# A change to a kernel

A Trainium2 kernel in Tile. Each change is traced through the code before it is run; then its result is given, and at the end why.

## The inputs

From the reference program:

~~~python
D_MODEL = 1024
BATCH = 1
SEQ = 512
DEPTH = 2
HEAD_DIM = 64
A_HEADS = 6
A_PATTERNS = ((128, 1), (512, 4), (2048, 16))
B_HEADS = 5
B_QK_DIM = 32
B_V_DIM = 64
C_HEADS = 5
C_Q_RANK = 192
C_KV_RANK = 128
C_NOPE_DIM = 64
C_ROPE_DIM = 32
C_V_DIM = 64
C_ROPE_THETA = 10000.0
ROPE_THETA = 500000.0
ROPE_FRACTION = 4
IN_COLS = (A_HEADS * HEAD_DIM, A_HEADS * HEAD_DIM, A_HEADS * HEAD_DIM,
           B_HEADS * 2 * B_QK_DIM, B_HEADS * 2 * B_QK_DIM, B_HEADS * B_V_DIM,
           C_Q_RANK, C_KV_RANK, C_ROPE_DIM)
IN_WIDTH = sum(IN_COLS)
MIX_WIDTH = A_HEADS * HEAD_DIM + B_HEADS * B_V_DIM + C_HEADS * C_V_DIM
N_EXPERTS = 16
CAPACITY_FACTOR = 2
EXPERT_FF = 1408
Q_BLOCK = 128
NORM_EPS = 1e-6
SUBLN_EPS = 1e-5
NEG_INF = -1e30
kernel_name = 'hybrid_dilated_diff_mla_ec_encoder'
_drawn_inputs = setup_inputs
def setup_inputs(seed: int = 0) -> dict:
    key = jax.random.key(seed)
    ks = jax.random.split(key, 24)
    f32 = jnp.float32
    def nrm(k, shape, fan_in):
        return jax.random.normal(k, shape, f32) * (fan_in ** -0.5)
    def gain(k, shape):
        return 1.0 + 0.02 * jax.random.normal(k, shape, f32)
    x = jax.random.normal(ks[0], (BATCH, SEQ, D_MODEL), f32)
    offsets = jax.random.randint(ks[1], (BATCH, 1), 0, 1024)
    positions = (jnp.arange(SEQ, dtype=jnp.int32)[None, :] + offsets).astype(jnp.int32)
    return {
        'x': x,
        'positions': positions,
        'attn_norm_g': gain(ks[2], (DEPTH, D_MODEL)),
        'w_in': nrm(ks[3], (DEPTH, D_MODEL, IN_WIDTH), D_MODEL),
        'lam_q1': 0.1 * jax.random.normal(ks[4], (DEPTH, B_QK_DIM), f32),
        'lam_k1': 0.1 * jax.random.normal(ks[5], (DEPTH, B_QK_DIM), f32),
        'lam_q2': 0.1 * jax.random.normal(ks[6], (DEPTH, B_QK_DIM), f32),
        'lam_k2': 0.1 * jax.random.normal(ks[7], (DEPTH, B_QK_DIM), f32),
        'diff_subln_g': gain(ks[8], (DEPTH, B_V_DIM)),
        'mla_q_norm_g': gain(ks[9], (DEPTH, C_Q_RANK)),
        'mla_w_uq': nrm(ks[10], (DEPTH, C_Q_RANK, C_HEADS * (C_NOPE_DIM + C_ROPE_DIM)), C_Q_RANK),
        'mla_kv_norm_g': gain(ks[11], (DEPTH, C_KV_RANK)),
        'mla_w_ukv': nrm(ks[12], (DEPTH, C_KV_RANK, C_HEADS * (C_NOPE_DIM + C_V_DIM)), C_KV_RANK),
        'dil_out_g': gain(ks[13], (DEPTH, A_HEADS * HEAD_DIM)),
        'mla_out_g': gain(ks[14], (DEPTH, C_HEADS * C_V_DIM)),
        'w_out': nrm(ks[15], (DEPTH, MIX_WIDTH, D_MODEL), MIX_WIDTH),
        'ffn_norm_g': gain(ks[16], (DEPTH, D_MODEL)),
        'w_router': nrm(ks[17], (DEPTH, D_MODEL, N_EXPERTS), D_MODEL),
        'w_gate': nrm(ks[18], (DEPTH, N_EXPERTS, D_MODEL, EXPERT_FF), D_MODEL),
        'w_up': nrm(ks[19], (DEPTH, N_EXPERTS, D_MODEL, EXPERT_FF), D_MODEL),
        'w_down': nrm(ks[20], (DEPTH, N_EXPERTS, EXPERT_FF, D_MODEL), EXPERT_FF),
        'final_norm_g': gain(ks[21], (D_MODEL,)),
    }
def setup_inputs(seed=0):
    import zlib
    import numpy as np
    out = dict(_drawn_inputs(seed))
    spreads = {}
    factors = {'lam_q1': 2.934,
     'lam_q2': 7.34,
     'lam_k2': 3.576,
     'diff_subln_g': 4.299,
     'mla_q_norm_g': 4.434,
     'mla_kv_norm_g': 2.698,
     'dil_out_g': 3.372,
     'mla_out_g': 3.927,
     'ffn_norm_g': 3.528,
     'final_norm_g': 2.776}
    for name, (base, spread) in spreads.items():
        noise = np.random.default_rng([zlib.crc32(name.encode()), seed]).standard_normal(out[name].shape)
        drawn = base * np.exp(spread * noise) if base else spread * noise
        out[name] = __import__('jax').numpy.asarray(drawn.astype(out[name].dtype))
    for name, factor in factors.items():
        out[name] = (out[name] * factor).astype(out[name].dtype)
    return out
~~~

## The kernel

This version passes the check below. Parts that the changes do not touch are left out, as marked.

~~~python
import math
from contextlib import ExitStack
import numpy as np
import concourse.bass as bass
import concourse.tile as tile
from concourse import mybir
from concourse.masks import make_identity
from concourse._compat import with_exitstack
F32 = mybir.dt.float32
F32R = mybir.dt.float32r
I32 = mybir.dt.int32
U32 = mybir.dt.uint32
AF = mybir.ActivationFunctionType
ALU = mybir.AluOpType
AX = mybir.AxisListType
PSUM = bass.MemoryType.PSUM
DRAM = bass.MemoryType.DRAM
P = 128
S = 512
D = 1024
L = 2
NT = S // P
KD = D // P
E = 16
FF = 1408
NJ = FF // P
CAP = 64
SLOT = 3072
RING = 3
EXTRA = 12
SEQ = "xxxxx0xxxx21hxxx"
TLAG = 2
W_AT = [59, 60, 62, 63, 64, 65, 67, 68]
FILL = {n: 2 for n in range(70, 80)}
SPAN = 2 * FF
LAG = 4
FIRST = 256
PB = 9
RB = 24
SA = 64 ** -0.5
SB = 32 ** -0.5
SC = 96 ** -0.5
BIG = 1.0e30
TWO_PI = 6.283185
INV_A = [1.0, 0.193922758102417, 0.03760603070259094, 0.00729266507551074, 0.001414213445968926,
         0.00027424818836152554, 5.3182957344688475e-05, 1.0313385246263351e-05]
INV_B = [1.0, 0.03760603070259094, 0.001414213445968926, 5.3182957344688475e-05]
INV_C = [1.0, 0.5623413324356079, 0.3162277638912201, 0.17782793939113617, 0.10000000149011612,
# ... lines 49 to 51 left out
SHUF_A = [i ^ 8 if i < 16 else i for i in range(32)]
SHUF_B = [i ^ 4 if i < 8 else i for i in range(32)]
SHUF_C = [i ^ 16 for i in range(32)]
PG_Q, PG_KV, PG_MIX, PG_LAM, PG_WR, PG_FFN, PG_N = 0, 2, 3, 11, 139, 267, 275
CN_INV, CN_MIXS, CN_MIXE, CN_BS, CN_REST, CN_N = 0, 1, 17, 81, 86, 89
ORDER = [6, 11, 7, 12, 8, 13, 9, 14, 10, 15, 0, 1, 2, 3, 4, 5]
def twelve_bits(v, n):
    out, rest = [], v
    for _ in range(n):
        m, e = math.frexp(rest)
        piece = math.ldexp(math.floor(m * 4096.0), e - 12)
        out.append(piece)
        rest -= piece
    return out
@with_exitstack
def body(ctx, tc, x_in, pos, w_in, w_uq, w_ukv, w_out, w_gate, w_up, w_down, gatt, gfin, params, consts, band, sel, out):
    nc = tc.nc
    cp = ctx.enter_context(tc.tile_pool(name="cp", bufs=1))
    ring = ctx.enter_context(tc.tile_pool(name="ring", bufs=1, reuse_waits="tile"))
    pp = ctx.enter_context(tc.tile_pool(name="pp", bufs=8, space=PSUM))
    dp = ctx.enter_context(tc.tile_pool(name="dp", bufs=1, space=DRAM))
    uid = [0]
    def nm(s):
        uid[0] += 1
        return f"{s}_{uid[0]}"
    def bank():
        return pp.tile([P, 512], F32, tag="ps", name=nm("ps"))
    state = {"extra": None}
    def slot(tag):
        return ring.tile([P, SLOT], F32, tag=tag, name=nm("slot"))
    def load(src, a, b):
        s = state["extra"]()
        v = s[:, : a * b].rearrange("p (a b) -> p a b", a=a)
        ins = nc.sync.dma_start(v, src)
        tc.keep_in_program_order(ins)
        return v
    cn = cp.tile([P, CN_N], F32, name="cn")
    x = cp.tile([P, NT, D], F32, name="x")
    gcol = cp.tile([P, L, KD], F32, name="gcol")
# ... lines 91 to 93 left out
    mhalf = cp.tile([P, 8], F32, name="mhalf")
    nc.vector.memset(mhalf, -0.5)
    ident = cp.tile([P, P], F32, name="ident")
    make_identity(nc, ident)
    ones = cp.tile([P, 1], F32, name="ones")
    nc.vector.memset(ones, 1.0)
    iota = cp.tile([P, P], F32, name="iota")
    tab_d = dp.tile([6, P, S], F32, name="tab_d")
    xs_d = [dp.tile([S, D], F32, name=f"xs_d{l}") for l in range(L)]
    bst_d = [dp.tile([P, 20, S], F32, name=f"bst_d{l}") for l in range(L)]
    ast_d = [dp.tile([6, P, 3, S], F32, name=f"ast_d{l}") for l in range(L)]
    def power(pool, v, n):
        r = pool.tile([P, 8], F32, tag="rr", bufs=RB, name=nm("r"))[:, :n]
        nc.gpsimd.tensor_tensor(r, v, mhalf[:, :n], op=ALU.pow)
        return r
    def row_rstd(pool, ss, n, eps):
        v = pool.tile([P, 8], F32, tag="rr", bufs=RB, name=nm("v"))[:, :1]
        nc.vector.tensor_scalar(v, ss, 1.0 / n, eps, op0=ALU.mult, op1=ALU.add)
        return power(pool, v, 1)
    def make_angles(pool):
        iota_i = pool.tile([P, S], I32, tag="P", bufs=PB, name="iota_i")[:, :P]
        nc.gpsimd.iota(iota_i, pattern=[[1, P]], base=0, channel_multiplier=0)
        nc.gpsimd.tensor_copy(iota, iota_i)
        sl = pool.tile([P, 6 * P], F32, tag="pt", bufs=4, name="sl")
        nc.sync.dma_start(sl, sel)
        w = [pool.tile([P, S], F32, tag="P", bufs=PB, name=f"tabw{i}").rearrange("p (a b) -> p a b", a=4) for i in range(2)]
# ... lines 120 to 124 left out
        V = nc.vector
        def frac(t):
            yield V.tensor_copy(ni, t)
            yield V.tensor_copy(nf, ni)
            yield V.tensor_sub(t, t, nf)
        def wrap(t):
            yield V.tensor_scalar(nf, t, 0.5, None, op0=ALU.is_gt)
            yield V.tensor_sub(t, t, nf)
            yield V.tensor_scalar(nf, t, -0.5, None, op0=ALU.is_lt)
            yield V.tensor_add(t, t, nf)
# ... lines 135 to 155 left out
        def sines():
            got = []
            for src, tag in ((f, "w0"), (u, "w1")):
                wide = pool.tile([P, S], F32, tag=tag, name=f"wide_{tag}")
                nc.gpsimd.memset(wide, 0.0)
                for t in range(NT):
                    q = slice(32 * t, 32 * t + 32)
                    nc.scalar.activation(wide[q, t * P : (t + 1) * P], src[q], AF.Sin, scale=TWO_PI)
                got.append(wide)
            return sl, got[0], got[1]
        return steps(), sines
    def make_tables(tabs, sl, cs, sn):
        for i in range(6):
            pt = bank()
            nc.tensor.matmul(pt, sl[:, i * P : (i + 1) * P], cs if i % 2 == 0 else sn, start=True, stop=True)
            q = slice(0, P) if i < 4 else slice(64, 96)
            if i % 2 == 0:
                nc.vector.tensor_scalar(tabs[i][q], pt[q], cn[q, CN_REST + i // 2 : CN_REST + i // 2 + 1], None, op0=ALU.add)
            else:
                nc.vector.tensor_copy(tabs[i][q], pt[q])
            nc.scalar.dma_start(tab_d[i, q], tabs[i][q])
    def attention(l, ap, wk, op):
        lam_init = 0.8 - 0.6 * math.exp(-0.3 * l)
        tab_c = ap.tile([P, 2, S], F32, name="tab_c")
        pg = ap.tile([P, PG_N], F32, name="pg")
        bandt = ap.tile([P, 896], F32, name="bandt")
        uq0 = ap.tile([P, 480], F32, name="uq0")
        uq1 = tab_c[0:64, 1, :480]
        ukv = ap.tile([P, 5, P], F32, name="ukv")
        rb = wk.tile([P, S], F32, tag="P", bufs=PB, name="rb")
        xh = op.tile([P, KD, S], F32R, tag="big", name="xh")
        xl = [wk.tile([P, 4, S], F32R, tag="st", bufs=4, name=nm("xl")) for _ in range(2)]
        def pump(n):
            for _ in range(n):
                next(steps, None)
# ... lines 191 to 203 left out
        def fetch():
            if len(loaded) < len(plan):
                c0, n, _ = plan[len(loaded)]
                v = slot(f"s{(len(loaded) + 2) % RING}")[:, : KD * n].rearrange("p (k f) -> p k f", k=KD)
                cuts = (0, 128, n) if not loaded else (0, n)
                for a, b in zip(cuts, cuts[1:]):
                    nc.sync.dma_start(v[:, :, a:b], w_in[l, :, c0 + a : c0 + b].rearrange("(k p) f -> p k f", p=P))
                loaded.append(v)
# ... lines 212 to 222 left out
        def weigh(i):
            if i < len(chunks):
                gi, cols, ks = chunks[i]
                for a, m in cols:
                    v = loaded[gi][:, ks[0] : ks[-1] + 1, a : a + m]
                    g = gcol[:, l, ks[0] : ks[-1] + 1].unsqueeze(2).to_broadcast([P, len(ks), m])
                    tc.keep_in_program_order(nc.gpsimd.tensor_tensor(v, v, g, op=ALU.mult))
        def split(i):
# ... lines 231 to 234 left out
            w = wk.tile([P, 2 * KD * P], F32R, tag="pt", bufs=4, name=nm("w"))[:, : 2 * len(ks) * n].rearrange("p (c k f) -> p c k f", c=2, k=len(ks))
# ... lines 236 to 243 left out
        def turn_x(t):
            for h in range(2):
                pt = bank()
                for k in range(4):
                    nc.tensor.transpose(pt[:, k * P : (k + 1) * P], x[:, t, (h * 4 + k) * P : (h * 4 + k + 1) * P], ident)
                pv = pt.rearrange("p (k s) -> p k s", k=4)
                hv = xh[:, h * 4 : h * 4 + 4, t * P : (t + 1) * P]
                nc.scalar.copy(hv, pv)
                nc.vector.tensor_tensor(xl[h][:, :, t * P : (t + 1) * P], pv, hv.bitcast(F32), op=ALU.subtract)
        def row_norms():
            ss = wk.tile([P, 8], F32, tag="rr", bufs=RB, name=nm("ss"))[:, :NT]
            for t in range(NT):
                junk = wk.tile([P, D], F32, tag="pt", bufs=4, name=nm("junk"))
                nc.scalar.activation(junk, x[:, t, :], AF.Square, accum_out=ss[:, t : t + 1])
            v = wk.tile([P, 8], F32, tag="rr", bufs=RB, name=nm("v"))[:, :NT]
            nc.vector.tensor_scalar(v, ss, 1.0 / D, 1e-6, op0=ALU.mult, op1=ALU.add)
            return power(wk, v, NT)
        def spread(r):
            b = bank()
            for t in range(NT):
                nc.tensor.matmul(b[:, t * P : (t + 1) * P], r[:, t : t + 1].to_broadcast([P, P]), ident, start=True, stop=True)
            nc.scalar.copy(rb, b)
# ... lines 266 to 277 left out
        def get_lam():
            lam4 = ap.tile([P, 2], F32, name="lam4")
            ljunk = ap.tile([P, 32], F32, name="ljunk")
            for i in range(2):
                a = PG_LAM + 64 * i
                tc.keep_in_program_order(nc.vector.tensor_mul(ljunk, pg[:, a : a + 32], pg[:, a + 32 : a + 64]))
                nc.vector.tensor_reduce(lam4[:, i : i + 1], ljunk, axis=AX.X, op=ALU.add)
            nc.scalar.activation(lam4, lam4, AF.Exp)
            nc.vector.tensor_sub(neglam, lam4[:, 1:2], lam4[:, 0:1])
            nc.vector.tensor_scalar(neglam, neglam, lam_init, None, op0=ALU.subtract)
            tc.keep_in_program_order(nc.vector.tensor_mul(mixg, pg[:, PG_MIX : PG_MIX + 8], cn[:, CN_MIXS + 8 * l : CN_MIXS + 8 * l + 8]))
        def rope(ps, dst, lo, hi, cos, sin, scale, shuf):
            raw = wk.tile([P, S], F32, tag="w0", name=nm("raw"))
            nc.vector.scalar_tensor_tensor(raw[lo:hi], ps, scale, rb[lo:hi], op0=ALU.mult, op1=ALU.mult)
            sw = wk.tile([P, S], F32, tag="w1", name=nm("sw"))
            nc.vector.stream_shuffle(sw[lo:hi], raw[lo:hi], shuf)
            rc = wk.tile([P, S], F32, tag="w2", name=nm("rc"))
            nc.gpsimd.tensor_tensor(rc[lo:hi], raw[lo:hi], cos[lo:hi], op=ALU.mult)
            nc.vector.tensor_tensor(sw[lo:hi], sw[lo:hi], sin[lo:hi], op=ALU.mult)
            nc.vector.tensor_tensor(dst, rc[lo:hi], sw[lo:hi], op=ALU.add)
        cqn2 = ap.tile([P, 2, S], F32, name="cqn")
        cqn = [cqn2[:, 0], tab_c[0:64, 0], cqn2[:, 1]]
        krope = ap.tile([P, 2, S], F32R, name="krope")
        vA = ap.tile([P, NT, 384], F32, name="vA")
        vB = ap.tile([P, NT, 320], F32, name="vB")
        vC = ap.tile([P, NT, 320], F32, name="vC")
        neglam = cp.tile([P, 1], F32, tag="neglam", name=nm("neglam"))
        mixg = cp.tile([P, KD], F32, tag="mixg", name=nm("mixg"))
        sq, cqr = {}, {}
        tabs = []
        def post_c(i, m):
            def go(b):
                n = min(m, 64) if i == 1 else m
                sq[i] = wk.tile([P, S], F32, tag="P", bufs=PB, name=nm("sq"))
                cqr[i] = wk.tile([P, S], F32, tag="P", bufs=PB, name=nm("cqr"))
                nc.vector.tensor_tensor(cqr[i][:n], b[:n], rb[:n], op=ALU.mult)
                nc.scalar.activation(sq[i][:n], cqr[i][:n], AF.Square)
                if i == 1:
                    roped = wk.tile([P, S], F32, tag="w3", name=nm("roped"))[64:96]
                    rope(b[64:96], roped, 64, 96, tabs[4], tabs[5], 1.0, SHUF_C)
                    nc.scalar.copy(krope[64:96, 0], roped)
                    nc.vector.tensor_tensor(krope[64:96, 1], roped, krope[64:96, 0].bitcast(F32), op=ALU.subtract)
            return go
        def c_sums():
            ps = bank()
            for t in range(NT):
                q = slice(t * P, (t + 1) * P)
                nc.tensor.matmul(ps[:, t : t + 1], sq[0][:, q], ones, start=True, stop=False)
                nc.tensor.matmul(ps[:, t : t + 1], sq[1][:64, q], ones[:64], start=False, stop=True)
                nc.tensor.matmul(ps[:, 4 + t : 5 + t], sq[2][:, q], ones, start=True, stop=True)
            v = wk.tile([P, 8], F32, tag="rr", bufs=RB, name=nm("v"))
            nc.vector.tensor_scalar(v[:, 0:4], ps[:, 0:4], 1.0 / 192, 1e-6, op0=ALU.mult, op1=ALU.add)
            nc.vector.tensor_scalar(v[:, 4:8], ps[:, 4:8], 1.0 / 128, 1e-6, op0=ALU.mult, op1=ALU.add)
            sq["r"] = power(wk, v, 8)
        def c_scale():
            for i0, i1, parts in ((0, 4, ((0, P, PG_Q), (1, 64, PG_Q + 1))), (4, 8, ((2, P, PG_KV),))):
                b = bank()
                for t in range(NT):
                    nc.tensor.matmul(b[:, t * P : (t + 1) * P], sq["r"][:, i0 + t : i0 + t + 1].to_broadcast([P, P]), ident, start=True, stop=True)
                for i, n, g in parts:
                    nc.vector.scalar_tensor_tensor(cqn[i][:n], cqr[i][:n], pg[:n, g : g + 1], b[:n], op0=ALU.mult, op1=ALU.mult)
        def c_values():
            for t in range(NT):
                pv = bank()
                nc.tensor.matmul(pv[:, :320].rearrange("p (h c) -> p h c", h=5), cqn[2][:, t * P : (t + 1) * P], ukv[:, :, 64:128], start=True, stop=True)
                nc.scalar.copy(vC[:, t, :], pv[:, :320])
        def halves(roped):
            hi = wk.tile([P, S], F32R, tag="P", bufs=PB, name=nm("hi"))
            lo = wk.tile([P, S], F32R, tag="P", bufs=PB, name=nm("lo"))
            nc.scalar.copy(hi, roped)
            nc.vector.tensor_tensor(lo, roped, hi.bitcast(F32), op=ALU.subtract)
            return hi.bitcast(F32), lo.bitcast(F32)
        def post_b(j):
            def go(b):
                roped = wk.tile([P, S], F32, tag="w3", name=nm("roped"))
                rope(b, roped, 0, P, tabs[2], tabs[3], cn[:, CN_BS + j : CN_BS + j + 1], SHUF_B)
                hi, lo = halves(roped)
                for r0, r1 in ((0, P),) if j != 2 else ((0, 64), (64, P)):
                    m0, m1 = 4 * j + r0 // 32, 4 * j + r1 // 32
                    for c, part in enumerate((hi, lo, hi, lo) if m0 < 10 else (hi, hi, lo, lo)):
                        nc.sync.dma_start(bst_d[l][32 * c : 32 * c + 32, m0:m1, :].rearrange("r m s -> m r s"), part[r0:r1])
            return go
        def post_a(j):
            def go(b):
                roped = wk.tile([P, S], F32, tag="w3", name=nm("roped"))
                rope(b, roped, 0, P, tabs[0], tabs[1], -SA if j < 3 else 1.0, SHUF_A)
                for c, part in enumerate(halves(roped)):
                    for i in range(2) if j > 2 else (c,):
                        h = 2 * (j % 3)
                        nc.sync.dma_start(ast_d[l][h : h + 2, 64 * i : 64 * i + 64, 0 if j < 3 else 1 + c, :], part)
            return go
        events = {}
        def at(step, order, fn):
            events.setdefault(step, []).append((order, len(events.get(step, ())), fn))
        def head_A(h):
            st = []
            def prep(n):
                s = wk.tile([P, 4, S], F32R, tag="st", bufs=4, name=nm("sa"))
                nc.gpsimd.dma_start(s[:, 0:3, :], ast_d[l][h])
                st.append(s)
            def score(ps, t, m):
                for c in range(2):
                    nc.tensor.matmul(ps, st[0][:, 0, t * P : (t + 1) * P], st[0][:, 1 + c, :], start=(c == 0), stop=(c == 1))
            return prep, score, True, 1, vA[:, :, h * 64 : h * 64 + 64]
        def head_B(h):
            st = []
            def prep(n):
                s = wk.tile([P, 4, S], F32R, tag="st", bufs=4, name=nm("st"))
                nc.gpsimd.dma_start(s.rearrange("p (c a) s -> p c (a s)", c=2), bst_d[l].rearrange("p (c a) s -> p c (a s)", c=2)[:, :, 2 * h * S : (2 * h + 2) * S])
                st.append(s)
            def score(ps, t, m):
                nc.tensor.matmul(ps, st[0][:, m, t * P : (t + 1) * P], st[0][:, 2 + m, :], start=True, stop=True)
            return prep, score, False, 2, vB[:, :, h * 64 : h * 64 + 64]
        def head_C(h):
            qk = []
            def prep(n):
                keep = {}
                def stack():
                    qk.append(wk.tile([P, 4, S], F32R, tag="st", bufs=4, name=nm("sc")))
                    nc.gpsimd.dma_start(qk[0][64:96, 2:4], krope[64:96].bitcast(F32))
                def up():
                    bq, bk = bank(), bank()
                    nc.tensor.matmul(bq[0:96], uq0[:, h * 96 : h * 96 + 96], cqn[0], start=True, stop=False)
                    nc.tensor.matmul(bq[0:96], uq1[:, h * 96 : h * 96 + 96], cqn[1], start=False, stop=True)
                    nc.tensor.matmul(bk[0:64], ukv[:, h, 0:64], cqn[2], start=True, stop=True)
                    keep["bq"], keep["k"] = bq, bk
                def out_q():
                    keep["q"] = q = wk.tile([P, S], F32, tag="w2", name=nm("q"))
                    nc.scalar.activation(q[0:96], keep["bq"][0:96], AF.Copy, scale=-SC)
                def hold_k():
                    kr = wk.tile([P, S], F32, tag="w3", name=nm("kr"))
                    nc.scalar.copy(kr[0:64], keep["k"][0:64])
                    keep["k"] = kr
                def out_k():
                    nc.scalar.copy(qk[0][0:64, 2], keep["k"][0:64])
                    nc.vector.tensor_tensor(qk[0][0:64, 3], keep["k"][0:64], qk[0][0:64, 2].bitcast(F32), op=ALU.subtract)
                V = nc.vector if n <= 0 else nc.gpsimd
                def turn_q():
                    keep["sw"] = sw = wk.tile([P, S], F32, tag="w1", name=nm("sw"))
                    nc.vector.stream_shuffle(sw[64:96], keep["q"][64:96], SHUF_C)
                    nc.gpsimd.tensor_tensor(keep["q"][64:96], keep["q"][64:96], tab_c[64:96, 0], op=ALU.mult)
                def mul_q():
                    V.tensor_tensor(keep["sw"][64:96], keep["sw"][64:96], tab_c[64:96, 1], op=ALU.mult)
                def add_q():
                    V.tensor_tensor(keep["q"][64:96], keep["q"][64:96], keep["sw"][64:96], op=ALU.add)
                def split_q():
                    nc.scalar.copy(qk[0][0:96, 0], keep["q"][0:96])
                    V.tensor_tensor(qk[0][0:96, 1], keep["q"][0:96], qk[0][0:96, 0].bitcast(F32), op=ALU.subtract)
# ... lines 426 to 432 left out
            def score(ps, t, m):
                s = qk[0]
                for n, (i, j) in enumerate(((0, 2), (1, 2), (0, 3))):
                    nc.tensor.matmul(ps, s[:96, i, t * P : (t + 1) * P], s[:96, j], start=(n == 0), stop=(n == 2))
# ... lines 437 to 442 left out
        def small():
            return wk.tile([P, 8], F32, tag="rr", bufs=RB, name=nm("sm"))
        def least(ps, mn, t):
            if t is None:
                nc.vector.tensor_reduce(mn, ps, axis=AX.X, op=ALU.min)
            else:
                o0 = 384 - t * P
                nc.vector.tensor_tensor_reduce(out=ps, in0=ps, in1=bandt[:, o0 : o0 + S], scale=1.0, scalar=3.0e38, op0=ALU.add, op1=ALU.min, accum_out=mn)
        def expo(ps, mn, lcol):
            e = wk.tile([P, S], F32, tag="P", bufs=PB, name=nm("P"))
            nc.scalar.activation(e, ps, AF.Exp, bias=mn, scale=-1.0, accum_out=lcol)
            return e
# ... lines 455 to 457 left out
            def scores():
                for m in range(maps):
                    ps.append(bank())
                    score(ps[m], t, m)
            def maxima():
                for m in range(maps):
                    mn.append(small()[:, :1])
                    least(ps[m], mn[m], t if masked else None)
            def exps():
                if maps == 2:
                    ls.append(small()[:, :1])
                for m in range(maps):
                    es.append(expo(ps[m], mn[m], ls[m]))
                keep[n] = es[0]
            def mix():
                nc.vector.reciprocal(ls[1], ls[1])
                nc.vector.scalar_tensor_tensor(ls[1], ls[1], neglam, lcol, op0=ALU.mult, op1=ALU.mult)
                nc.vector.scalar_tensor_tensor(es[0], es[1], ls[1], es[0], op0=ALU.mult, op1=ALU.add)
# ... lines 476 to 482 left out
        def turn(n):
            m, i, t = units[n]
            e, pt = ent.pop(n), pairs[m][0][i]
            b = bank()
            for kc in range(NT):
                nc.tensor.transpose(b[:, kc * P : (kc + 1) * P], e[:, kc * P : (kc + 1) * P], ident)
            def evac():
                bv = b.rearrange("p (k s) -> p k s", k=NT)
                dv = pt[:, :, t * P : (t + 1) * P]
                if True:
                    nc.scalar.copy(dv, bv)
                else:
                    nc.vector.tensor_copy(dv, bv)
            at(n + LAG + 1, 1, evac)
        def values(m, s):
            pts, lp = pairs[m]
# ... lines 499 to 503 left out
            def copy():
                keep["o"] = oc = wk.tile([P, S], F32, tag="w3", name=nm("oc"))
                nc.scalar.copy(oc, o)
                keep["l"] = l2 = wk.tile([P, 8], F32, tag="lp", bufs=4, name=nm("l2"))
                nc.vector.tensor_mul(l2, lp, lp)
                nc.vector.tensor_mul(l2, l2, cn[:, CN_MIXE + 8 * m : CN_MIXE + 8 * m + 8])
            def back():
                keep["t"] = tk = bank()
                for t in range(NT):
                    nc.tensor.transpose(tk[:, t * P : (t + 1) * P], keep["o"][:, t * P : (t + 1) * P], ident)
            def square():
                keep["q"] = sq_ = wk.tile([P, S], F32, tag="w0", name=nm("sq"))
                nc.scalar.activation(sq_, keep["t"], AF.Square)
            def total():
                ss = wk.tile([P, 8], F32, tag="lp", bufs=4, name=nm("ss"))
                nc.vector.tensor_reduce(ss, keep["q"].rearrange("p (g c) -> p g c", c=64), axis=AX.X, op=ALU.add)
                nc.vector.scalar_tensor_tensor(ss, ss, 1.0 / 64, keep["l"], op0=ALU.mult, op1=ALU.add)
                keep["r"] = r = wk.tile([P, 8], F32, tag="lp", bufs=4, name=nm("r"))
                nc.gpsimd.tensor_tensor(r, ss, mhalf, op=ALU.pow)
            def scale():
                keep["y"] = y = wk.tile([P, S], F32, tag="w0", name=nm("y"))
                nc.vector.tensor_tensor(y.rearrange("p (g c) -> p g c", c=64), keep["t"].rearrange("p (g c) -> p g c", c=64), keep["r"].unsqueeze(2).to_broadcast([P, 8, 64]), op=ALU.mult)
            def forth():
                keep["b"] = b = bank()
                for t in range(NT):
                    nc.tensor.transpose(b[:, t * P : (t + 1) * P], keep["y"][:, t * P : (t + 1) * P], ident)
            def place():
                if m >= 6:
                    ol.append(wk.tile([P, S], F32R, tag="w1", name=nm("ol")))
                nc.scalar.activation(oh[:, m, :], keep["b"], AF.Copy, scale=mixg[:, m : m + 1])
                nc.vector.scalar_tensor_tensor(ol[m], keep["b"], mixg[:, m : m + 1], oh[:, m, :].bitcast(F32), op0=ALU.mult, op1=ALU.subtract)
            for d, o_, fn in ((1, 2, copy), (2, 6, back), (3, 2, square), (4, 2, total), (6, 2, scale), (7, 6, forth), (8, 2, place)):
                at(s + d, o_, fn)
        for pos, h in enumerate(ORDER):
            first = 8 * (pos // 2)
            n = -3 if pos == 0 else max(8, first - 7) if h < 11 else 0 if pos == 3 else first - 6
            at(n, -1, lambda pos=pos, n=n: heads[pos][0](n))
        def start(n):
            m, i, t = units[n]
            if m not in pairs:
                pairs[m] = [wk.tile([P, NT, S], F32, tag="pt", bufs=4, name=nm("pt")) for _ in range(2)], wk.tile([P, 8], F32, tag="lq", bufs=3, name=nm("lq"))
            _, score, masked, maps, _ = heads[2 * m + i]
            unit(n, score, masked, pairs[m][1][:, 2 * t + i : 2 * t + i + 1], maps, ent)
        last = len(units)
        def step(n):
            if 0 <= n < last:
                start(n)
            if 0 <= n - LAG < last:
                at(n, 4, lambda n=n: turn(n - LAG))
                if units[n - LAG][1:] == (1, NT - 1):
                    at(n + 2, 6, lambda n=n: values(units[n - LAG][0], n + 2))
            while events.get(n):
                events[n].sort(key=lambda q: q[:2])
                events[n].pop(0)[2]()
            events.pop(n, None)
        hooks = {4: c_sums, 5: get_lam, 6: c_scale, 7: c_values}
        hooks.update({i: lambda i=i: step(i - feature_major) for i in range(8, feature_major)})
        pump(100)
        held = []
        for i in range(len(chunks)):
            w, m = ready
            if i < feature_major:
                b = bank()
                passes = ((0, lambda k: xh[:, k, :]), (0, lambda k: xl[k // 4][:, k % 4, :]), (1, lambda k: xh[:, k, :]))
                order = [(j, k) for j in range(3) for k in range(KD)] if i == 0 else [(j, k) for k in range(KD) for j in range(3)]
                for n, (j, k) in enumerate(order):
                    nc.tensor.matmul(b[:m], w[:, passes[j][0], k, :m], passes[j][1](k), start=(n == 0), stop=(n == 3 * KD - 1))
            else:
                ks = chunks[i][2]
                if ks[0] == 0:
                    acc = [bank() for _ in range(NT)]
                for kk, k in enumerate(ks):
                    for t in range(NT):
                        q = slice(t * P, (t + 1) * P)
                        for j, (c, xs) in enumerate(((0, xh[:, k, q]), (1, xh[:, k, q]), (0, xl[k // 4][:, k % 4, q]))):
                            nc.tensor.matmul(acc[t][:, :m], xs, w[:, c, kk, :], start=(k == 0 and j == 0), stop=(k == KD - 1 and j == 2))
                    if kk == 0:
                        step(i - feature_major)
            if i + 1 < len(chunks):
                ready = split(i + 1)
            if i == 2:
                tab_ab = wk.tile([P, 4, S], F32, tag="pt", bufs=4, name="tab_ab")
# ... lines 586 to 592 left out
            if i < feature_major:
                held.append((posts[i], b))
                if i == 1:
                    spread(rstd)
                if i > 0:
                    for fn, b in held:
                        fn(b)
                    held = []
            elif ks[-1] == KD - 1:
                dst = vB if chunks[i][0] == 5 else vA
                for t in range(NT):
# ... lines 604 to 606 left out
        oh = op.tile([P, KD, S], F32R, tag="big", name="oh")
        raw, wh, wl = {}, {}, {}
        def fetch_out(k0, k1, v):
            for j in range(2):
                h, step_ = ORDER[2 * k0 + j], ORDER[2 * k0 + 2 + j] - ORDER[2 * k0 + j] if k1 > k0 + 1 else 1
                src = w_out[l].rearrange("(h r) d -> r h d", r=64)[:, h : h + (k1 - k0 - 1) * step_ + 1 : step_, :]
                nc.sync.dma_start(v[64 * j : 64 * j + 64], src)
            for k in range(k0, k1):
                raw[k] = v[:, k - k0, :]
        va = slot("s0")[:, : 3 * D].rearrange("p (k f) -> p k f", k=3)
        vb = slot("s1")[:, : 3 * D].rearrange("p (k f) -> p k f", k=3)
        fetch_out(0, 3, va)
        fetch_out(3, 5, vb[:, 0:2])
        fetch_out(5, 6, vb[:, 2:3])
        vc = ring.tile([P, 6, S], F32R, tag="s2", name=nm("ol"))
        ol = [vc[:, m, :] for m in range(6)]
        def split_w(k):
            if k == 6:
                v = ring.tile([P, 3, D], F32R, tag="s1", name=nm("w6"))
                wh[6], wl[6], wh[7] = ([v[:, i, h * S : h * S + S] for h in range(2)] for i in range(3))
            elif k == 7:
                wl[7] = [wk.tile([P, S], F32R, tag="w2", name=nm("wl")) for h in range(2)]
            else:
                v = wk.tile([P, 2, D], F32R, tag="pt" if k in (2, 3) else "st", bufs=4, name=nm("w"))
                wh[k], wl[k] = ([v[:, i, h * S : h * S + S] for h in range(2)] for i in range(2))
                nc.scalar.copy(v[:, 0, :], raw[k])
                nc.vector.tensor_tensor(v[:, 1, :], raw[k], v[:, 0, :].bitcast(F32), op=ALU.subtract)
                return
            for h in range(2):
                part = raw[k][:, h * S : h * S + S]
                nc.scalar.copy(wh[k][h], part)
                nc.vector.tensor_tensor(wl[k][h], part, wh[k][h].bitcast(F32), op=ALU.subtract)
        for k in range(KD):
            at(W_AT[k], 7, lambda k=k: split_w(k))
        at(W_AT[2], 8, lambda: fetch_out(6, 8, slot("s0")[:, : 2 * D].rearrange("p (k f) -> p k f", k=2)))
        blocks = {}
        def product(t):
            if t not in blocks:
                blocks[t] = [0, bank(), bank()]
            i = blocks[t][0]
            blocks[t][0] += 1
            k = i if t < 2 else (0, 1, 4, 5, 2, 3, 6, 7)[i]
            q = slice(t * P, (t + 1) * P)
            hi, lo = oh[:, k, q], ol[k][:, q]
            for j, (o, w) in enumerate(((hi, wh[k]), (hi, wl[k]), (lo, wh[k]))):
                for h in range(2):
                    nc.tensor.matmul(blocks[t][1 + h], o, w[h], start=(i == 0 and j == 0), stop=(i == KD - 1 and j == 2))
        def residual(t):
            for h in range(2):
                xv = x[:, t, h * 512 : h * 512 + 512]
                nc.vector.tensor_tensor(xv, blocks[t][1 + h], xv, op=ALU.add)
        def project(t):
            product(t)
            if blocks[t][0] == KD:
                residual(t)
            return blocks[t][0] < KD
        n = len(chunks) - feature_major
        while n < last or any(k >= n for k in events):
            for _ in range(FILL.get(n, 0)):
                t = next((t for t in range(2) if blocks.get(t, [0])[0] < KD - 1), None)
                if t is not None:
                    product(t)
            step(n)
            n += 1
        return project
    for l in range(L):
        with ExitStack() as es:
            ap = es.enter_context(tc.tile_pool(name=f"at{l}", bufs=1, reuse_waits="tile"))
            wk = es.enter_context(tc.tile_pool(name=f"wk{l}", bufs=2, reuse_waits="tile"))
            op = es.enter_context(tc.tile_pool(name=f"op{l}", bufs=1, side="right", reuse_waits="tile"))
            project = attention(l, ap, wk, op)
            spots = {}
            def spot(tag, shape, n, name, dtype=F32):
                if tag not in spots or spots[tag][1] + n > spots[tag][2]:
                    size = 2048 if tag == "pt" else S
                    spots[tag] = [wk.tile([P, size], F32, tag=tag, **({"bufs": 4} if tag == "pt" else {}), name=nm(name)), 0, size]
                v, o, _ = spots[tag]
                spots[tag][1] += n
                v = v[: shape[0], o : o + n]
                if dtype != F32:
                    v = v.bitcast(dtype)
                return v if len(shape) == 2 else v.rearrange("p (a b) -> p a b", a=shape[1])
            pg = cp.tile([P, 136], F32, tag="pgf", name=nm("pgf"))
            nc.scalar.dma_start(pg, params[l, :, PG_WR : PG_WR + 136])
            gf = pg[:, 128:136]
            wr = pg[:, 0:128].rearrange("p (k e) -> p k e", k=KD)
            nc.vector.tensor_tensor(wr, wr, gf.unsqueeze(2).to_broadcast([P, KD, E]), op=ALU.mult)
            rows_f = cp.tile([P, 16], F32, tag="rows_f", bufs=2, name=nm("rows_f"))
            rows_u = cp.tile([P, 8], U32, tag="rows_u", bufs=2, name=nm("rows_u"))
            size = (FIRST, S - FIRST)
            aff = [spot("w0", [E, n], n, "aff") for n in size]
            spare = [spot("w0", [E, n], n, "spare") for n in size]
            vals = [spot("w3", [E, CAP], CAP, "vals") for _ in range(2)]
            idx = [spot("w3", [E, CAP], CAP, "idx", U32) for _ in range(2)]
            junk = [spot("pt", [P, S], S, "junk") for _ in range(2)]
            xTs = [spot("pt", [P, 4, P], S, "xT") for _ in range(2)]
            xss = [spot("pt", [P, D], D, "xs") for _ in range(2)]
            xTs.append(spot("w3", [P, 4, P], S, "xT"))
            turns = {"xT": 0, "junk": 0}
            def rr():
                return wk.tile([P, 8], F32, tag="rr", bufs=RB, name=nm("rr"))[:, :1]
            ss, pl, rs = {}, {}, {}
            def square(t, h):
                if h == 0:
                    ss[t] = wk.tile([P, 8], F32, tag="rr", bufs=RB, name=nm("ss"))[:, :2]
                nc.scalar.activation(junk[h], x[:, t, h * S : (h + 1) * S], AF.Square, accum_out=ss[t][:, h : h + 1])
            def stats(t):
                v, r = rr(), rr()
                nc.vector.tensor_add(v, ss[t][:, 0:1], ss[t][:, 1:2])
                nc.vector.tensor_scalar(v, v, 1.0 / D, 1e-6, op0=ALU.mult, op1=ALU.add)
                nc.gpsimd.tensor_tensor(r, v, mhalf[:, :1], op=ALU.pow)
                rs[t] = r
            def save(t):
                xs = xss[t % 2]
                nc.scalar.activation(xs, x[:, t, :], AF.Copy, scale=rs[t])
                nc.gpsimd.dma_start(xs_d[l][t * P : (t + 1) * P, :], xs)
            def logits(t, h):
# ... lines 724 to 729 left out
                def go():
                    if h == 0:
                        pl[t] = bank()
                    for k in range(4):
                        kk = 4 * h + k
                        nc.tensor.matmul(pl[t][:, :E], xT[:, k, :], wr[:, kk, :], start=(kk == 0), stop=(kk == KD - 1))
                return go
            def choose(t):
# ... lines 738 to 740 left out
                a = wk.tile([P, E], F32, tag="a", bufs=2, name=nm("a"))
                asum = rr()
                nc.scalar.activation(a, pl[t][:, :E], AF.Exp, bias=mx, scale=rs[t], accum_out=asum)
                nc.vector.reciprocal(asum, asum)
                nc.vector.tensor_scalar(a, a, asum, None, op0=ALU.mult)
                def go():
                    pa = bank()
                    nc.tensor.transpose(pa[:E, :P], a, ident)
                    g, o = (0, t * P) if t * P < FIRST else (1, t * P - FIRST)
                    nc.vector.tensor_copy(aff[g][:, o : o + P], pa[:E, :P])
                return go
            def best(h):
                for i in range(8):
                    o = (i if h == 0 else 7 - i) * 8
                    v8 = vals[h][:, o : o + 8]
                    src, dst = (aff, spare)[i % 2][h], (spare, aff)[i % 2][h]
                    nc.vector.max(v8, src)
                    if i < 7:
                        nc.vector.match_replace(dst, v8, src, -1.0)
                    nc.vector.max_index(idx[h][:, o : o + 8], v8, src)
            go = {}
            def turn_x(t, h):
                go[t, h] = logits(t, h)
            def add_up(t):
                go.pop((t, 0))()
                go.pop((t, 1))()
                go[t] = choose(t)
                save(t)
            def settle(t):
                go.pop(t)()
                if (t + 1) * P == FIRST:
                    best(0)
            def hook(t):
                return [lambda: turn_x(t, 0)], [lambda: turn_x(t, 1), lambda: stats(t)], [lambda: add_up(t)], [lambda: settle(t)]
            def squares(t):
                for h in range(2):
                    square(t, h)
            a0, a1, a2 = hook(0), hook(1), hook(2)
            for t in range(2):
                while project(t):
                    pass
                squares(t)
            between = {0: a0[0], 2: a0[1], 4: a0[2], 5: a1[0], 7: a0[3] + a1[1], 9: a1[2], 11: a1[3], 17 - TLAG: a2[0], 19 - TLAG: a2[1], 20 - TLAG: a2[2]}
            for i, t in enumerate([2] * TLAG + [2, 3] * (KD - TLAG) + [3] * TLAG):
                for fn in between.pop(i, ()):
                    fn()
                if not project(t):
                    squares(t)
            for i in sorted(between):
                for fn in between[i]:
                    fn()
            t = NT - 1
            turn_x(t, 0)
            settle(t - 1)
            turn_x(t, 1)
            stats(t)
            add_up(t)
            settle(t)
            best(1)
            ia = spot("w3", [E, CAP], CAP, "ia")
# ... lines 801 to 808 left out
            nc.vector.tensor_max(vb, vals[0], vb)
            nc.vector.tensor_scalar(ib, ib, float(FIRST), None, op0=ALU.add)
            nc.vector.tensor_sub(ia, ia, ib)
            nc.vector.tensor_mul(ia, ia, first)
# ... lines 813 to 820 left out
        with tc.tile_pool(name=f"fx{l}", bufs=1, reuse_waits="tile") as fx, tc.tile_pool(name=f"fw{l}", bufs=2, side="right", reuse_waits="tile") as fw:
            hold = {"n": 0, "x": 0}
            def wide():
                return fw.tile([P, SPAN], F32, tag="hx", bufs=1, name=nm("hx"))
            def extra():
                n = hold["n"]
                hold["n"] += 1
                kind = SEQ[n] if n < len(SEQ) else SEQ.replace("h", "")[(n - len(SEQ)) % (len(SEQ) - 1)]
                if kind == "h":
                    return wide()
                if kind in "012":
                    return slot("s" + kind)
                i = hold["x"] % EXTRA
                hold["x"] += 1
                return fx.tile([P, SPAN], F32, tag=f"xslot{i}", name=nm("xslot"))
            state["extra"] = extra
            def gather(p):
                xg = fw.tile([P, D], F32, tag="xy", bufs=1, name=nm("xg"))
                nc.gpsimd.indirect_dma_start(out=xg, out_offset=None, in_=xs_d[l], in_offset=bass.IndirectOffsetOnAxis(ap=rows_u[:, p : p + 1], axis=0))
                return xg
            def tokens(p, xg):
                xe = fw.tile([P, KD, P], F32, tag="xe", bufs=1, name=nm("xe"))
                for h in range(2):
                    b = bank()
                    for k in range(4):
                        nc.tensor.transpose(b[:, k * P : (k + 1) * P], xg[:, (h * 4 + k) * P : (h * 4 + k + 1) * P], ident)
                    nc.vector.tensor_tensor(xe[:, h * 4 : h * 4 + 4, :], b.rearrange("p (k s) -> p k s", k=4), gf[:, h * 4 : h * 4 + 4].unsqueeze(2).to_broadcast([P, 4, P]), op=ALU.mult)
                oh = fw.tile([P, S], F32R, tag="oh", bufs=1, name=nm("oh"))
                for t in range(NT):
                    nc.vector.tensor_scalar(oh[:, t * P : (t + 1) * P], iota, float(t * P), rows_f[:, p : p + 1], op0=ALU.add, op1=ALU.is_equal)
                return xe, oh
            def scatter(oh, y):
                for t in range(NT):
                    for h in range(2):
                        b = bank()
                        nc.tensor.matmul(b, oh[:, t * P : (t + 1) * P].bitcast(F32), y[:, h * 512 : h * 512 + 512], start=True, stop=True)
                        xv = x[:, t, h * 512 : h * 512 + 512]
                        nc.vector.tensor_tensor(xv, b, xv, op=ALU.add)
# ... lines 859 to 862 left out
            for p in range(8):
# ... lines 864 to 907 left out
                if p < 7:
                    y = fw.tile([P, D], F32, tag="xy", bufs=1, name=nm("y"))
# ... lines 910 to 919 left out
            def last_scatter(t):
                for h in range(2):
                    b = bank()
                    for part in (yh, yl):
                        nc.tensor.matmul(b, oh[:, t * P : (t + 1) * P], part[:, h * 512 : h * 512 + 512], start=(part is yh), stop=(part is yl))
                    xv = x[:, t, h * 512 : h * 512 + 512]
                    nc.vector.tensor_tensor(xv, b, xv, op=ALU.add)
# ... lines 927 to 929 left out
            else:
# ... lines 931 to 934 left out
                rs = cp.tile([P, 3, NT], F32, name="rs")
                def scale_out(t):
                    nc.vector.scalar_tensor_tensor(outs[t], x[:, t, :], rs[:, 2, t : t + 1], gt, op0=ALU.mult, op1=ALU.mult)
                    (nc.sync if t % 2 == 0 else nc.scalar).dma_start(out[t * P : (t + 1) * P, :], outs[t])
# ... lines 939 to 947 left out
def shape_constants():
# ... lines 949 to 952 left out
    head = np.repeat(ORDER, 64)
# ... lines 954 to 975 left out
    return consts, band, np.tile(sel.reshape(32, 6 * P), (4, 1))
_INS = ["x", "positions", "w_in", "mla_w_uq", "mla_w_ukv", "w_out", "w_gate", "w_up", "w_down", "gatt", "gfin", "params", "consts", "band", "sel"]
# ... lines 978 to 999 left out
def kernel(**inputs):
# ... lines 1001 to 1005 left out
    for name in _INS:
        v = np.ascontiguousarray(got[name])
        arrays[f"in_{name}_dram"] = v
        args.append(nc.dram_tensor(f"in_{name}_dram", v.shape, mybir.dt.from_np(v.dtype), kind="ExternalInput").ap())
    args.append(nc.dram_tensor("out_0_dram", (S, D), F32, kind="ExternalOutput").ap())
# ... lines 1011 to 1015 left out
~~~

## The check

Each version is built for the chip and then run in the instruction-level simulator with its race detector on. The run must end, and the outputs must be finite and agree with the reference within bounds. A version can fail by a data race, a semaphore race, a deadlock, NaN or inf, wrong values, a read of memory that it has not written, or a refusal by the build. The simulator fills memory that was never written with NaN and refuses most reads of bytes that still belong to an earlier tile. Tile gives a tile its slot at its first write; tiles of one tag take their slots in the order in which the code first writes them, while other ready work may be reordered; a deadlock over slots is found when the kernel is built. The race detector takes semaphore waits and drains, with what follows from them, as order. Queue order serves between TensorE's matmuls and transposes, except in the row-tile case below; on another engine it does not order a compute instruction's write after an earlier compute instruction's read, whatever the distance. It also counts as data races, when nothing orders them, two engines on one PSUM bank and 32-partition quadrant, reads included; two matmuls from different row tiles of one tiling mode into one bank and quadrant; and two Pool instructions in which different Q7 cores both read or both write the same 16 partitions, the cores being counted from each operand's start partition. A wait on an engine's compute instruction covers its earlier compute instructions. Most reads of SBUF or PSUM bytes last written under another tensor's name are refused, padding included.

## Change 1, to the kernel above

~~~diff
--- before.py
+++ after.py
@@ -28,13 +28,14 @@
 SLOT = 3072
 RING = 3
 EXTRA = 12
-SEQ = "xxxxx0xxxx21hxxx"
-TLAG = 2
-W_AT = [59, 60, 62, 63, 64, 65, 67, 68]
-FILL = {n: 2 for n in range(70, 80)}
+SEQ = "xxxxxxxxx201hxxx"
+HOOKS = [0, 4, 8, 10, 13, 16, 19, 24, 25, 27, 29, 31]
+EARLY_END = 14
+W_AT = [62, 63, 63, 64, 65, 66, 67, 68]
+FILL = {n: 2 for n in range(70, 78)}
 SPAN = 2 * FF
 LAG = 4
-FIRST = 256
+FIRST = 384
 PB = 9
 RB = 24
 SA = 64 ** -0.5
@@ -528,8 +529,6 @@
                 for t in range(NT):
                     nc.tensor.transpose(b[:, t * P : (t + 1) * P], keep["y"][:, t * P : (t + 1) * P], ident)
             def place():
-                if m >= 6:
-                    ol.append(wk.tile([P, S], F32R, tag="w1", name=nm("ol")))
                 nc.scalar.activation(oh[:, m, :], keep["b"], AF.Copy, scale=mixg[:, m : m + 1])
                 nc.vector.scalar_tensor_tensor(ol[m], keep["b"], mixg[:, m : m + 1], oh[:, m, :].bitcast(F32), op0=ALU.mult, op1=ALU.subtract)
             for d, o_, fn in ((1, 2, copy), (2, 6, back), (3, 2, square), (4, 2, total), (6, 2, scale), (7, 6, forth), (8, 2, place)):
@@ -620,61 +619,71 @@
         fetch_out(5, 6, vb[:, 2:3])
         vc = ring.tile([P, 6, S], F32R, tag="s2", name=nm("ol"))
         ol = [vc[:, m, :] for m in range(6)]
+        def cut(v):
+            return [v[:, h * S : h * S + S] for h in range(2)]
+        def fetch_late():
+            for k, tag in ((6, "w2"), (7, "w1")):
+                v = [wk.tile([P, S], F32, tag=tag, name=nm("raw")) for h in range(2)]
+                for h in range(2):
+                    for j in range(2):
+                        head = ORDER[2 * k + j]
+                        nc.sync.dma_start(v[h][64 * j : 64 * j + 64], w_out[l, 64 * head : 64 * head + 64, h * S : h * S + S])
+                raw[k] = v
         def split_w(k):
-            if k == 6:
-                v = ring.tile([P, 3, D], F32R, tag="s1", name=nm("w6"))
-                wh[6], wl[6], wh[7] = ([v[:, i, h * S : h * S + S] for h in range(2)] for i in range(3))
-            elif k == 7:
-                wl[7] = [wk.tile([P, S], F32R, tag="w2", name=nm("wl")) for h in range(2)]
-            else:
-                v = wk.tile([P, 2, D], F32R, tag="pt" if k in (2, 3) else "st", bufs=4, name=nm("w"))
-                wh[k], wl[k] = ([v[:, i, h * S : h * S + S] for h in range(2)] for i in range(2))
-                nc.scalar.copy(v[:, 0, :], raw[k])
-                nc.vector.tensor_tensor(v[:, 1, :], raw[k], v[:, 0, :].bitcast(F32), op=ALU.subtract)
-                return
-            for h in range(2):
-                part = raw[k][:, h * S : h * S + S]
-                nc.scalar.copy(wh[k][h], part)
-                nc.vector.tensor_tensor(wl[k][h], part, wh[k][h].bitcast(F32), op=ALU.subtract)
+            if k % 2 == 0:
+                lo = wk.tile([P, 2, D], F32R, tag="st", bufs=4, name=nm("wl"))
+                wl.update({k + i: lo[:, i] for i in range(2)})
+                if k < 4:
+                    hi = wk.tile([P, 2, D], F32R, tag="pt", bufs=4, name=nm("wh"))
+                    wh.update({k + i: hi[:, i] for i in range(2)})
+            if k == 4:
+                hi = ring.tile([P, 3, D], F32R, tag="s0", name=nm("wh"))
+                wh.update({k + i: hi[:, i] for i in range(3)})
+            if k == 7:
+                v = ring.tile([P, 3 * D], F32R, tag="s1", name=nm("wh"))
+                wh[7] = v[:, 0:D]
+                ol.extend(v[:, D + i * S : D + i * S + S] for i in range(2))
+            for src, hi, lo in [(raw[k], wh[k], wl[k])] if k < 6 else zip(raw[k], cut(wh[k]), cut(wl[k])):
+                nc.scalar.copy(hi, src)
+                nc.vector.tensor_tensor(lo, src, hi.bitcast(F32), op=ALU.subtract)
         for k in range(KD):
             at(W_AT[k], 7, lambda k=k: split_w(k))
-        at(W_AT[2], 8, lambda: fetch_out(6, 8, slot("s0")[:, : 2 * D].rearrange("p (k f) -> p k f", k=2)))
+        at(48, 7, fetch_late)
         blocks = {}
-        def product(t):
+        def product(t, k, parts="abc"):
             if t not in blocks:
                 blocks[t] = [0, bank(), bank()]
-            i = blocks[t][0]
-            blocks[t][0] += 1
-            k = i if t < 2 else (0, 1, 4, 5, 2, 3, 6, 7)[i]
             q = slice(t * P, (t + 1) * P)
             hi, lo = oh[:, k, q], ol[k][:, q]
-            for j, (o, w) in enumerate(((hi, wh[k]), (hi, wl[k]), (lo, wh[k]))):
+            for part in parts:
+                o, w = {"a": (hi, wl[k]), "b": (hi, wh[k]), "c": (lo, wh[k])}[part]
+                i = blocks[t][0]
+                blocks[t][0] += 1
                 for h in range(2):
-                    nc.tensor.matmul(blocks[t][1 + h], o, w[h], start=(i == 0 and j == 0), stop=(i == KD - 1 and j == 2))
+                    nc.tensor.matmul(blocks[t][1 + h], o, w[:, h * S : h * S + S], start=(i == 0), stop=(i == 3 * KD - 1))
+            if blocks[t][0] == 3 * KD:
+                residual(t)
         def residual(t):
             for h in range(2):
                 xv = x[:, t, h * 512 : h * 512 + 512]
                 nc.vector.tensor_tensor(xv, blocks[t][1 + h], xv, op=ALU.add)
-        def project(t):
-            product(t)
-            if blocks[t][0] == KD:
-                residual(t)
-            return blocks[t][0] < KD
+        early = [(t, k) for t in range(2) for k in range(KD)]
+        early.remove((0, KD - 1))
+        early.insert(EARLY_END, (0, KD - 1))
         n = len(chunks) - feature_major
         while n < last or any(k >= n for k in events):
             for _ in range(FILL.get(n, 0)):
-                t = next((t for t in range(2) if blocks.get(t, [0])[0] < KD - 1), None)
-                if t is not None:
-                    product(t)
+                if len(early) > 2:
+                    product(*early.pop(0))
             step(n)
             n += 1
-        return project
+        return product, early
     for l in range(L):
         with ExitStack() as es:
             ap = es.enter_context(tc.tile_pool(name=f"at{l}", bufs=1, reuse_waits="tile"))
             wk = es.enter_context(tc.tile_pool(name=f"wk{l}", bufs=2, reuse_waits="tile"))
             op = es.enter_context(tc.tile_pool(name=f"op{l}", bufs=1, side="right", reuse_waits="tile"))
-            project = attention(l, ap, wk, op)
+            product, early = attention(l, ap, wk, op)
             spots = {}
             def spot(tag, shape, n, name, dtype=F32):
                 if tag not in spots or spots[tag][1] + n > spots[tag][2]:
@@ -776,22 +785,22 @@
                 for h in range(2):
                     square(t, h)
             a0, a1, a2 = hook(0), hook(1), hook(2)
+            for t, k in early:
+                product(t, k)
             for t in range(2):
-                while project(t):
-                    pass
                 squares(t)
-            between = {0: a0[0], 2: a0[1], 4: a0[2], 5: a1[0], 7: a0[3] + a1[1], 9: a1[2], 11: a1[3], 17 - TLAG: a2[0], 19 - TLAG: a2[1], 20 - TLAG: a2[2]}
-            for i, t in enumerate([2] * TLAG + [2, 3] * (KD - TLAG) + [3] * TLAG):
+            todo = [(t, k, "a") for t in (2, 3) for k in range(KD)] + [(t, k, "bc") for t in (2, 3) for k in range(KD)]
+            between = dict(zip(HOOKS, (a0[0], a0[1], a0[2], a1[0], a0[3] + a1[1], a1[2], a1[3], [lambda: squares(2)], a2[0], a2[1], a2[2], a2[3])))
+            for i, (t, k, parts) in enumerate(todo):
                 for fn in between.pop(i, ()):
                     fn()
-                if not project(t):
-                    squares(t)
+                product(t, k, parts)
+            squares(3)
             for i in sorted(between):
                 for fn in between[i]:
                     fn()
             t = NT - 1
             turn_x(t, 0)
-            settle(t - 1)
             turn_x(t, 1)
             stats(t)
             add_up(t)
~~~

### Trace

**Step 1. The hunks in order.**
- Constants: `SEQ` moves the ring letters, `TLAG` goes, `HOOKS` and `EARLY_END` arrive, `W_AT` and `FILL` change, and `FIRST` goes from 256 to 384.
- `place`: the two `w1` tiles for `ol[6]` and `ol[7]` go.
- `fetch_late` (new): four raw tiles, two of tag `w2` and two of `w1`, filled by sync DMA at step 48.
- `split_w`: low halves in four `st` tiles, high halves in two `pt` tiles, ring `s0` (k 4 to 6) and ring `s1` (k 7, plus `ol[6]` and `ol[7]`). The late `slot("s0")` fetch goes.
- `product` takes `(t, k, parts)` and counts single passes; `project` becomes the list `early`.
- Tail: `todo` and `HOOKS` replace the interleave, and the separate `settle(t - 1)` goes.

**Step 2. `SEQ`.** The new string has 9 + 3 + 1 + 3 = 16 letters: twelve x, one each of 2, 0 and 1, and `h` at index 12 as before. Twelve x per period keeps `hold["x"] % EXTRA` aligned. Each ring letter still occurs once per period. Could a load be too wide for its x slot? One expert's gate matrix is 8 * 1408 = 11264 elements per partition, which is four loads of 2816 = `SPAN`; the down matrix is 11 * 1024, also 11264. The printed lines do not give the split, but both strings put most loads in x slots.

Could the program-ordered sync loads wait for something behind them? Each slot's earlier readers (products, scalings, tail work) stand earlier in the code, and the printed tail DMAs use gpsimd and scalar. No cycle appears.

**Step 3. Event times.** The last unit of pair m is 8m+7, so its turn is at step 8m+11. `values` runs at 8m+13 and `place` eight later, at 8m+21: step 69 for m=6 and step 77 for m=7. The body of `units` is left out; 64 units of 2 by 4 per pair fit the printed conditions.

Does `ol[6]` exist at step 69? `ol.extend(...)` runs in `split_w(7)` at `W_AT[7]` = 68. It appends indices 6 and 7 after the six views of `vc`, so both exist in time.

**Step 4. `fetch_late` and tags `w1`, `w2` (bufs 2).** Four tiles fill both tags from step 48 until the splits at 67 and 68. Does anything take `w1` or `w2` in between? The printed users are `rope`, `head_C` and, for layer 0's tables, `sines`. The C preps sit at pos 1, 3, 5, 7, 9; pos 9 has first = 32 and prep step 26, and its pair's scores begin at unit 32. All are past by 48. The old `w1` use in `place` is deleted, and `square` and `scale` use `w0`, `copy` uses `w3`. Parts of `unit` and `values` are unseen.

Rows: k=6 gives heads `ORDER[12]`, `ORDER[13]` = 2, 3, and k=7 gives 4, 5. The removed `fetch_out(6, 8, ...)` took h=2 and 3 with step 2, so the rows agree. The j loop writes partitions 0–63 and 64–127 and each h has its own tile, so every byte that `split_w` reads has been written.

**Step 5. `split_w` by hand.**
- Step 62, k=0: `st` tile gives wl[0], wl[1]; `pt` tile gives wh[0], wh[1].
- Step 63, k=1 then k=2 (registration order breaks the tie): k=2 makes wl[2], wl[3], wh[2], wh[3].
- Step 65, k=4: `st` for wl[4], wl[5]; `s0` [P, 3, 1024] for wh[4], wh[5], wh[6].
- Step 67, k=6: `st` for wl[6], wl[7]. Step 68, k=7: `s1`.

Is `s0` still needed at 65? It held raw[0..2], last read at 63. `s1` held raw[3..5], last read at 66, and is retaken at 68. Its first write is wh[7]; `ol[6]` at columns 1024–1535 and `ol[7]` at 1536–2047 are written by `place` before any product reads them. `va` and `vb` are therefore never read after reuse.

For k of 6 or 7, `zip(raw[k], cut(wh[k]), cut(wl[k]))` pairs 512-column pieces; for smaller k, all three operands are [P, 1024]. Types are as before: F32 source, F32R outputs, the subtraction reading a F32 bitcast. All operands are in SBUF.

**Step 6. `st` and `pt` supply (4 each).** The A heads at pos 12 and 13 are prepared at step 41, pos 14 and 15 at 49. The first pair's tiles end with unit 55, so steps 62 and 63 have two free. The last pair's scores belong to units 56–63, started by step 63; the remaining tiles come at 65 and 67, behind those readers in code. For `pt`, pair 6 is consumed by `values` at 61, giving two tiles for 62 and 63. Pair 7 is consumed at 69, and the tail's `spot("pt")` needs two tiles: junk and xT 4 * 512 = 2048, xss 2 * 1024. That makes 2 + 2 = 4, with no wait on later code.

**Step 7. `early` and the fill.** Removing (0,7) leaves 15 entries, and inserting at 14 gives (0,0..6), (1,0..6), (0,7), (1,7). `len(early) > 2` allows 14 pops: two per step at 70 to 76, none at 77. Is (0,6) late enough? It is the seventh pop, at 73, after `place` of m=6 at 69. Both k=7 entries run in the tail, after 77.

Counts: each t takes 8 * 3 = 24 passes, so `start` comes at i=0 and `stop` at i=23 on both banks, and `residual` fires when the count is 24. The terms hi·wl, hi·wh, lo·wh are the old three. `w[:, h * S : h * S + S]` fits the new unsplit [P, D] views.

**Step 8. PSUM.** Do the long groups exhaust eight banks? Blocks 0 and 1 hold four and are released by `residual` before `todo`. Blocks 2 and 3 hold four through i=23, leaving four for transposes, `pl[t]` and `pa`, each drained by nearby code. Every long group owns its banks, so no other group's `first_mm` clears its bits, which the Trainium skill's PSUM page says happens per bank and quadrant.

**Step 9. Tail schedule.** `todo` is (2,a) at 0–7, (3,a) at 8–15, (2,bc) at 16–23, (3,bc) at 24–31. `HOOKS` and the function tuple both have 12 entries. `squares(2)` at 24 follows `residual(2)` at 23. Then come a2: turn at 25, stats at 27, `add_up` at 29, `settle(2)` at 31. For t=0: turn 0, stats 4, `add_up` 8, settle 13. `squares(3)` follows the residual at 31. Does dropping `settle(t - 1)` lose one? It is now a2[3], so `go.pop(2)` happens once.

**Step 10. `FIRST` = 384.** `aff` is 384 + 128 = 512 columns, exactly one `w0` tile, and `spare` another. Tokens t=0,1,2 write offsets 0, 128, 256 of group 0; t=3 writes offset 0 of group 1. `settle(2)` meets 3 * 128 == 384 and runs `best(0)` with all columns written. `best(1)` draws 64 of 128. Merging the top 64 of each part covers the global top 64 for any cut, and the index offset uses `float(FIRST)`. Some merge lines are left out, but the printed ones follow the constant.

**Step 11. Forecast.** No fault was found. The riskiest new access is the use of ring `s1` for wh[7] and `ol[6..7]` over raw[3..5]; it is closed by `W_AT` placing `split_w(5)` at 66 and `split_w(7)` at 68, ahead of `place` at 69. The remaining doubt is the unseen lines that might use `w1` or `w2` after step 48. The forecast is a pass.

Verdict before the run: it passes the check (chance of passing: 86 in 100).

### Result

The version passed the check.

## Why change 1 passed

A near version read memory that it had not written, or went out of bounds:

~~~text
RuntimeError: Attempt to read data for sbuf tensor vals_656_2795 (id: 460) accessed memory that's potentially conflicting with
  - oc_640_2687 (line 505, id: 448)
~~~

From that version to this one (the hunks that bear on the fault; 3 others are left out):

~~~diff
--- before.py
+++ after.py
@@ -29,11 +29,12 @@
 RING = 3
 EXTRA = 12
-SEQ = "xxxxx0xxxx21hxxx"
-TLAG = 8
-W_AT = [59, 60, 62, 63, 64, 65, 67, 68]
-FILL = {n: 2 for n in range(70, 80)}
+SEQ = "xxxxxxxxx201hxxx"
+HOOKS = [0, 4, 8, 10, 13, 16, 19, 24, 25, 27, 29, 31]
+EARLY_END = 14
+W_AT = [62, 63, 63, 64, 65, 66, 67, 68]
+FILL = {n: 2 for n in range(70, 78)}
 SPAN = 2 * FF
 LAG = 4
-FIRST = 256
+FIRST = 384
 PB = 9
 RB = 24
@@ -777,14 +786,15 @@
                     square(t, h)
             a0, a1, a2 = hook(0), hook(1), hook(2)
+            for t, k in early:
+                product(t, k)
             for t in range(2):
-                while project(t):
-                    pass
                 squares(t)
-            between = {0: a0[0], 2: a0[1], 4: a0[2], 5: a1[0], 7: a0[3] + a1[1], 9: a1[2], 11: a1[3], 17 - TLAG: a2[0], 19 - TLAG: a2[1], 20 - TLAG: a2[2]}
-            for i, t in enumerate([2] * TLAG + [2, 3] * (KD - TLAG) + [3] * TLAG):
+            todo = [(t, k, "a") for t in (2, 3) for k in range(KD)] + [(t, k, "bc") for t in (2, 3) for k in range(KD)]
+            between = dict(zip(HOOKS, (a0[0], a0[1], a0[2], a1[0], a0[3] + a1[1], a1[2], a1[3], [lambda: squares(2)], a2[0], a2[1], a2[2], a2[3])))
+            for i, (t, k, parts) in enumerate(todo):
                 for fn in between.pop(i, ()):
                     fn()
-                if not project(t):
-                    squares(t)
+                product(t, k, parts)
+            squares(3)
             for i in sorted(between):
                 for fn in between[i]:
@@ -792,5 +802,4 @@
             t = NT - 1
             turn_x(t, 0)
-            settle(t - 1)
             turn_x(t, 1)
             stats(t)
~~~

The place most easily broken is the tail's schedule dictionary. `vals[0]` is written only by `best(0)`, which only `settle` starts, when `(t + 1) * P == FIRST`.

The near version has `TLAG = 8`, so `17 - TLAG` is 9 and `19 - TLAG` is 11. The same literal already holds `9: a1[2], 11: a1[3]`, and a Python dict keeps the later value. `add_up(1)` and `settle(1)` vanish. With `FIRST = 256`, `settle(1)` is the call that starts `best(0)`, so `vals[0]` is never written. Its bytes in the `w3` slot still belong to `oc`, as the message says of `vals_656_2795` and `oc_640_2687`. The refused read is likely in the merge, of which `nc.vector.tensor_max(vb, vals[0], vb)` is printed; some merge lines are not.

Here `dict(zip(HOOKS, ...))` pairs 12 different steps with 12 entries, so no call is lost. `a2[3]` at 31 is `settle(2)`, and 3 * 128 = 384 = `FIRST` starts `best(0)`. The kernel before the change was protected by `TLAG = 2`, whose keys 15, 17 and 18 collide with none.

The rule comes from the code (dict keys) and from the check's refusal of bytes that belong to an earlier tile.

On a chip. No chip run of this version is shown, and a pass in the simulator leaves that open.

The trace in hindsight. The forecast was right. Steps 9 and 10 decided it: they place `settle(2)` at 31 and show that it starts `best(0)`. Step 9 counts 12 entries on both sides but does not say that the keys differ, and walks t=0 and t=2 only; t=1 recounts to 10, 13, 16 and 19.

Step 11 names the `s1` reuse as riskiest, while the near run failed on `vals`. 

Steps 2, 3, 4 and 10 rested partly on left-out lines (the load split, `units`, `unit` and `values`, the merge). The pass settles for the simulator the doubt about `w1` and `w2` after step 48.

To carry over. When hooks are keyed by computed step numbers in a dict, evaluate every key and check that none repeats, then follow each dropped or moved call to the buffer that it alone fills.
